# A change to a kernel

A Trainium2 kernel in raw Bass. Each change is traced through the code before it is run; then its result is given, and at the end why.

## The inputs

From the reference program:

~~~python
D_MODEL = 1024
BATCH = 1
SEQ = 512
DEPTH = 2
N_ATTN_HEADS = 8
HEAD_DIM = 64
ATTN_WIDTH = N_ATTN_HEADS * HEAD_DIM
LRU_WIDTH = D_MODEL // 2
LRU_BLOCKS = 8
LRU_BLOCK = LRU_WIDTH // LRU_BLOCKS
LRU_CONV = 4
LRU_C = 8.0
CONV_WIDTH = D_MODEL // 2
CONV_KERNEL = 31
MOBA_BLOCK = 256
MOBA_TOPK = 3
MOBA_QCHUNK = 64
IDX_HEADS = 8
IDX_DIM = 64
DSA_TOPK_MAX = 256
DSA_QCHUNK = 128
REL_BUCKETS = 32
REL_MAX_EXACT = REL_BUCKETS // 2
REL_MAX_DIST = 128
D_FF = 2816
EPS = 1e-6
NEG = -1e30
EVEN_SPLITS = (LRU_WIDTH, LRU_WIDTH, ATTN_WIDTH, ATTN_WIDTH, ATTN_WIDTH)
ODD_SPLITS = (2 * CONV_WIDTH, ATTN_WIDTH, ATTN_WIDTH, ATTN_WIDTH, IDX_HEADS * IDX_DIM, IDX_DIM, IDX_HEADS)
kernel_name = 'hybrid_rglru_moba_conformer_dsa_macaron'
~~~

The reference program's inputs, by name, type and shape:

~~~text
x: float32 [1, 512, 1024]
rel_bias: float32 [32, 8]
ffn1_norm: float32 [2, 1024]
ffn1_w_gate: float32 [2, 1024, 2816]
ffn1_w_up: float32 [2, 1024, 2816]
ffn1_w_down: float32 [2, 2816, 1024]
mix_norm: float32 [2, 1024]
ffn2_norm: float32 [2, 1024]
ffn2_w_gate: float32 [2, 1024, 2816]
ffn2_w_up: float32 [2, 1024, 2816]
ffn2_w_down: float32 [2, 2816, 1024]
ev_w_in: float32 [1, 1024, 2560]
ev_conv_w: float32 [1, 4, 512]
ev_conv_b: float32 [1, 512]
ev_ra_w: float32 [1, 8, 64, 64]
ev_ra_b: float32 [1, 512]
ev_ix_w: float32 [1, 8, 64, 64]
ev_ix_b: float32 [1, 512]
ev_lambda: float32 [1, 512]
ev_q_norm: float32 [1, 64]
ev_k_norm: float32 [1, 64]
ev_w_out: float32 [1, 1024, 1024]
od_w_in: float32 [1, 1024, 3144]
od_dw_w: float32 [1, 31, 512]
od_dw_b: float32 [1, 512]
od_ln_g: float32 [1, 512]
od_ln_b: float32 [1, 512]
od_q_norm: float32 [1, 64]
od_k_norm: float32 [1, 64]
od_w_out: float32 [1, 1024, 1024]
~~~

## The kernel

This version passes the check below. Parts that the changes do not touch are left out, as marked.

~~~python
from contextlib import ExitStack
import numpy as np
import concourse.bass as bass
from concourse import mybir
F32 = mybir.dt.float32
F32R = mybir.dt.float32r
ALU = mybir.AluOpType
ACT = mybir.ActivationFunctionType
AX_X = mybir.AxisListType.X
ds = bass.ds
P = 128
T = 512
TT = T // P
D = 1024
KT = D // P
# ... lines 16 to 23 left out
HD = 64
# ... lines 25 to 52 left out
CONV_UNITS = TE_TAPS // KT
ODD_IN = [3 + CONV_UNITS, 3 + CONV_UNITS, 3 + CONV_UNITS, 3]
EVEN_UNITS = 4 * EVEN_IN + OUT_UNITS
ODD_FIRST = IDX_IN + GLU_IN + CONV_UNITS
ODD_BASE = [ODD_FIRST + sum(ODD_IN[:i]) for i in range(5)]
ODD_UNITS = ODD_BASE[4] + OUT_UNITS
# ... lines 59 to 82 left out
def build(nc, xt_in, w_stream, vec_in, bd_in, relb_in, onehot_in, ident_in, out):
    with ExitStack() as ctx:
        top = [(nc.sbuf_base + 31) // 32 * 32]
        def sb(name, shape, dt=F32, at=None):
            size = int(np.prod(shape[1:])) * 4
            if at is None:
                at, top[0] = top[0], top[0] + (size + 31) // 32 * 32
            return nc.alloc_sbuf_tensor_at(name, shape, dt, offset=at)
        def sem(name):
            return ctx.enter_context(nc.semaphore(name))
# ... lines 93 to 96 left out
        w_lo_3rd = sb("w_lo_3rd", [P, UNIT], F32R, at=top[0] - 4 * UNIT)
        w_hi = sb("w_hi", [P, 2, UNIT], F32R)
        w_lo = sb("w_lo", [P, 2, UNIT], F32R)
        a_hi = sb("a_hi", [P, 8 * T], F32R)
        gelu_1_at = top[0] + 7 * T * 4
        a_lo = sb("a_lo", [P, 8 * T], F32R)
        vec = sb("vec", [P, NVEC])
        ident = sb("ident", [P, P])
        ones = sb("ones", [P, P])
        small = sb("small", [P, 8])
        rcol = sb("rcol", [P, TT])
# ... lines 108 to 124 left out
        v_hi = sb("v_hi", [P, 2, TT, 3 * HD], F32R)
        v_lo = sb("v_lo", [P, 2, TT, 3 * HD], F32R)
        hstd = sb("hstd", [P, 16])
# ... lines 128 to 132 left out
        pt_hi = sb("pt_hi", [P, TT, T], F32R)
        pt_lo = sb("pt_lo", [P, TT, T], F32R)
# ... lines 135 to 141 left out
        gelu = [sb("gelu_0", [P, T])[:, :], sb("gelu_1", [P, T], at=gelu_1_at)[:, :]]
# ... lines 143 to 150 left out
        wi = sb("wi", [P, TT * HEADS])[:, :]
# ... lines 152 to 156 left out
        branch_sum = c_pad[0][:, 0:T]
# ... lines 158 to 169 left out
        ps_t = ctx.enter_context(nc.psum_tensor("ps_t", [P, 2, T], F32))
        ps_unit = ctx.enter_context(nc.psum_tensor("ps_unit", [P, 2, T], F32))
        ps_misc = ctx.enter_context(nc.psum_tensor("ps_misc", [P, T], F32))
        ps_y = ctx.enter_context(nc.psum_tensor("ps_y", [P, T], F32))
# ... lines 174 to 179 left out
        unit_done = sem("unit_done")
# ... lines 181 to 212 left out
        hstd_done = sem("hstd_done")
        hinv_done = sem("hinv_done")
        kn_done = sem("kn_done")
# ... lines 216 to 229 left out
        y_lo_done = sem("y_lo_done")
# ... lines 231 to 240 left out
        sig_i_done = sem("sig_i_done")
# ... lines 242 to 279 left out
        cen_done = sem("cen_done")
        cen_sq_done = sem("cen_sq_done")
        var_mm = sem("var_mm")
        ln_std_done = sem("ln_std_done")
# ... lines 284 to 317 left out
        def _(sp):
# ... lines 319 to 351 left out
            for n in range(ODD_END, ODD_END + RAW):
# ... lines 353 to 355 left out
                else:
                    sp.wait_ge(unit_done, max(m for m in range(ODD_START, ODD_END) if (m - ODD_START) % ODD_RAW == 0) + 1)
# ... lines 358 to 374 left out
        def _(pool):
# ... lines 376 to 401 left out
            constant(1, ones[:, :], 1.0)
            constant(2, small[:, 0:1], EPS)
            constant(3, table[:, T:SKEW], NEG)
            constant(4, head_sel[:, :], 0.0)
            for h in range(2):
                constant(5 + h, head_sel[h * HD:(h + 1) * HD, h:h + 1], 1.0)
            for b, buf in enumerate((v_hi, v_lo)):
                for par in range(2):
                    constant(7 + 2 * b + par, buf[:, par, :, HD:2 * HD].bitcast(F32), 0.0)
            pool.wait_ge(vec_landed, 16)
            for c, name in enumerate(("ev_q", "od_q")):
                nc.gpsimd.tensor_scalar(gq8[:, c:c + 1], gain(name, 0), HD ** -0.5, None, ALU.mult).then_inc(gq_done, 1)
# ... lines 414 to 422 left out
            if "odd" in PHASES:
                for n in range(ODD_START, ODD_START + 3):
                    add_raw(n)
                pool.wait_ge(unit_done, UNIT_BASE[PHASES.index("odd")])
# ... lines 427 to 434 left out
        def _(pe):
# ... lines 436 to 441 left out
            def start_unit(n, is_first=False):
                if in_odd(n):
                    k = n - ODD_START
                    pe.wait_ge(w_hi_done, n + 1)
                    pe.wait_ge(lo_landed[k % ODD_RAW], 16 * (k // ODD_RAW + 1))
                    lo_of_unit[0] = odd_lo(n)
                else:
                    pe.wait_ge(w_lo_done, n + (1 - after_odd[0]))
                    lo_of_unit[0] = None
                if not is_first:
                    pe.wait_ge(unit_read, n - 1)
            def blocks(s, ks, rhs_hi, rhs_lo, nk=KT, wait=None):
                lo = w_lo[:, s, :] if lo_of_unit[0] is None else lo_of_unit[0]
                for k in ks:
                    if wait:
                        wait(k)
                    w = slice(k * P, (k + 1) * P)
                    mm = product(ps_unit[:, s, :], w_hi[:, s, w], lo[:, w], rhs_hi(k), rhs_lo(k),
                                 k == 0, k == nk - 1)
                return mm
            def of_x(hi):
                return (lambda k: xs_hi[:, k, :]) if hi else (lambda k: xs_lo[:, k, :])
            def of_a(hi):
                buf = a_hi if hi else a_lo
                return lambda k: buf[:, k * T:(k + 1) * T]
            def first_units(i):
                n = UNIT_BASE[i]
                start_unit(n, is_first=n < 2)
                blocks(n % 2, range(KT), of_x(1), of_x(0),
                       wait=lambda k: pe.wait_ge(x_lo_done, KT * i + k + 1)).then_inc(unit_done, 1)
                pe.wait_ge(const_done, 2)
                pe.wait_ge(acc_done, KT * (i + 1))
                for t in range(TT):
                    mm = pe.matmul(ps_misc[:, t:t + 1], acc[:, t * P:(t + 1) * P], ones[:, 0:1], start=True, stop=True)
                mm.then_inc(ssq_done, 1)
                n += 1
                start_unit(n, is_first=n < 2)
                blocks(n % 2, range(KT // 2), of_x(1), of_x(0))
# ... lines 480 to 488 stand in the diff
                first_units(i)
                for k in (2, 3):
                    x_unit(n0 + k, (n0 + k) % 2)
                if i == 0:
                    pe.wait_ge(c_landed, 16 * 4)
                    pe.matmul(ps_y[0:HEADS, :], relb, onehot, start=True, stop=True).then_inc(table_mm, 1)
                n, tile = n0, tile0
                for g, tiles in enumerate(GROUPS):
                    with pe.Fori(1 if g == 0 else 0, tiles // 2) as it:
                        for k in range(4):
                            x_unit(it * 4 + (n + k), (n0 + k) % 2)
                    n, tile = n + 2 * tiles, tile + tiles
                    with pe.Fori(0, KT // 4) as it:
                        for k in range(4):
                            start_unit(it * 4 + (n + k))
                            blocks((n0 + k) % 2, range(tiles), of_a(1), of_a(0), nk=tiles,
                                   wait=lambda f: pe.wait_ge(a_lo_done, tile - tiles + f + 1) if k == 0 else None
                                   ).then_inc(unit_done, 1)
                    n += KT
# ... lines 508 to 523 stand in the diff
            def spread_k(a):
                pe.wait_ge(kdiag_done, a + 1)
                pe.wait_ge(v_lo_done, a + 1)
                for t in range(TT):
                    b = slice(t * P, (t + 1) * P)
                    mm = pe.matmul(ps_misc[:, b], diag[:, b], ident[:, :], start=True, stop=True)
                mm.then_inc(kbc_done, 1)
            def score(a, r):
                R, h, n = 8 * a + r, r // 4, (r % 4 + 1) * P
                if r == 0:
                    pe.wait_ge(k_lo_done, a + 1)
                    pe.wait_ge(q_lo_done, a + 1)
                if R >= 2:
                    pe.wait_ge(*scores_read((R - 2) // 8, (R - 2) % 8))
                f, t = slice(h * HD, (h + 1) * HD), slice(n - P, n)
                product(ps_s[:, R % 2, 0:n], q_hi[f, a % 2, t], q_lo[f, a % 2, t], k_hi[f, a % 2, 0:n],
                        k_lo[f, a % 2, 0:n], True, True).then_inc(score_done, 1)
            def turn(a, r):
                R = 8 * a + r
                pe.wait_ge(prob_done, R + 1)
                if R >= 2:
                    pe.wait_ge(pt_lo_done, R - 1)
                for j in range(r % 4 + 1):
                    mm = pe.transpose(ps_t[:, R % 2, j * P:(j + 1) * P], probs[:, R % 2, j * P:(j + 1) * P], ident[:, :])
                mm.then_inc(turned_done, 1)
            def weigh(a, h):
                pe.wait_ge(pt_lo_done, 8 * a + 4 * h + 4)
                if h == 0 and a < 4:
# ... lines 552 to 557 stand in the diff
                                 pt_hi[:, j, j * P:T], pt_lo[:, j, j * P:T], h == 0 and j == 0, h == 1 and j == TT - 1)
                mm.then_inc(pv_done, 1)
            def attend(a, p, first):
                if p == 0 and not first:
                    weigh(a - 1, 1)
                if p == 3:
                    weigh(a, 0)
                for r in (2 * p - 2, 2 * p - 1):
                    if r >= 0:
                        turn(a, r)
                if p < 4:
                    score(a, 2 * p)
                    score(a, 2 * p + 1)
            def lru_gate(j, which):
                if which == 0:
                    pe.wait_ge(xc_lo_done, j + 1)
                    if j:
                        pe.wait_ge(y_lo_done, j)
                    pe.wait_ge(bd_lo_done, 1)
                else:
                    pe.wait_ge(sig_r_done, j + 1)
                product(ps_y[:, :], bdr_hi[:, which, j, :], bdr_lo[:, which, j, :], xc_hi[:, :], xc_lo[:, :],
                        True, True).then_inc(gate_r_done if which == 0 else gate_i_done, 1)
            def out_blocks(ps, n, at, i, ks, first, last):
                for p, k in enumerate(ks):
                    if n == out_base(i) and k < 4:
                        pe.wait_ge(l_lo_done, k + 1 if PHASES[i] == "even" else 4 + k + 1)
                    w, y = slice((at + p) * P, (at + p + 1) * P), slice(k * T, (k + 1) * T)
                    lo = odd_lo(n) if in_odd(n) else w_lo[:, n % 2, :]
                    mm = product(ps, w_hi[:, n % 2, w], lo[:, w], a_hi[:, y], a_lo[:, y],
                                 first and p == 0, last and p == len(ks) - 1)
                return mm
            def mix_out(i, a):
# ... lines 591 to 594 left out
                for u in range(5):
                    if is_even and u == 1:
                        lru_gate(3, 0)
# ... lines 598 to 602 left out
                    if is_even and u == 1:
                        lru_gate(3, 1)
                    if u < SPLIT_TILES:
# ... lines 606 to 609 left out
                        pe.wait_ge(y_lo_done, a)
                        out_blocks(ps_unit[:, m % 2, :], m, len(early) - 1, i, early[-1:], False, True).then_inc(unit_done, 1)
# ... lines 612 to 617 left out
                pe.wait_ge(y_lo_done, a + 1)
                m = n + SPLIT_TILES
                for d in range(SPLIT_TILES):
                    out_blocks(late_bank(i, d), m, d * len(late_ks), i, late_ks, True, True).then_inc(
                        late(i, d, late_done, unit_done)[0], 1)
                for m in range(n + SPLIT_TILES + 1, n + OUT_UNITS):
                    if m > n + SPLIT_TILES + 1:
                        start_unit(m)
                        out_blocks(ps_unit[:, m % 2, :], m, 0, i, early, True, False)
                    out_blocks(ps_unit[:, m % 2, :], m, len(early), i, late_ks, False, True).then_inc(unit_done, 1)
            def even(i):
                n0 = UNIT_BASE[i]
                for it in range(4):
                    for u in range(5):
# ... lines 632 to 654 stand in the diff
                n = (t + 1) * P
                if q == 0:
                    pe.wait_ge(qi_lo_done, 4)
                    pe.wait_ge(ki_landed, 32)
                if q >= 2:
                    pe.wait_ge(relu_done, q - 1)
                else:
                    pe.wait_ge(scaled_q_done, 32)
                f = slice(h % 2 * HD, h % 2 * HD + HD)
                qi = slice((4 + h // 2) * T + t * P, (4 + h // 2) * T + (t + 1) * P)
                product(ps_s[:, q % 2, 0:n], a_hi[f, qi], a_lo[f, qi], ki_hi[f, 0:n], ki_lo[f, 0:n],
                        True, True).then_inc(idx_done, 1)
            def odd(i):
                n0 = UNIT_BASE[i]
                first_units(i)
                for u in range(IDX_IN):
                    n = n0 + GLU_FIRST + u
                    x_unit(n, n % 2)
                    if u == 2:
                        pe.wait_ge(unit_read, n0 + GLU_FIRST + 1)
                        pe.wait_ge(rstd_done, i + 1)
                        for t in range(TT):
                            mm = pe.transpose(ps_misc[:, t * P:(t + 1) * P], t0[:, t * P:(t + 1) * P], ident[:, :])
                        mm.then_inc(wi_turned, 1)
                for m in range(GLU_FIRST, GLU_IN):
                    n, q = n0 + IDX_IN + m, FIRST_ROW[m]
                    start_unit(n)
                    for part, rows in enumerate(ROWS_AFTER[m]):
                        mm = blocks(n % 2, (2 * part, 2 * part + 1), of_x(1), of_x(0))
                        if part == 3:
                            mm.then_inc(unit_done, 1)
                        for _ in range(rows):
                            index_row(q)
                            q += 1
                for c in range(CONV_UNITS):
                    conv_unit(0, c, n0 + IDX_IN + GLU_IN + c)
# ... lines 691 to 720 stand in the diff
                    pe.wait_ge(kn_done, 7)
                    pe.matmul(ps_misc[:, :], ones[:, :], branch_sum, start=True, stop=True).then_inc(mean_mm, 1)
                if u == 2:
# ... lines 724 to 730 stand in the diff
                    pe.wait_ge(ln_diag_done, 1)
                    pe.wait_ge(unit_read, out_base(PHASES.index("odd")) - 1)
                    pe.matmul(ps_norm, ones[:, :], branch_diag, start=True, stop=True).then_inc(ln_bc_done, 1)
            for i, phase in enumerate(PHASES):
                {"ffn": ffn, "even": even, "odd": odd}[phase](i)
        @block.scalar
        def _(act):
            def minus_hi(n):
                k = n - ODD_START
                act.wait_ge(odd_landed[k % ODD_RAW], 16 * (k // ODD_RAW + 1))
                act.wait_ge(unit_done, n - 2)
                act.activation(odd_lo(n), raw[:, ODD_SLOT[k % ODD_RAW], :], ACT.Copy, scale=-1.0).then_inc(minus_hi_done, 1)
            def odd_hi(n):
                if n == ODD_START:
                    minus_hi(n)
                act.wait_ge(unit_done, n - 1)
# ... lines 747 to 750 left out
            def split_hi(n, slot, s, is_first=False):
# ... lines 752 to 759 left out
                if not is_first:
                    act.wait_ge(unit_done, n - 1)
# ... lines 762 to 764 left out
            def split_x(i, d):
                act.activation(xs_hi[:, d, :], xt_tile(d), ACT.Copy, scale=gain("norm", i * KT + d)).then_inc(x_hi_done, 1)
# ... lines 767 to 769 left out
            def norm_std(i):
                act.wait_ge(ssq_done, i + 1)
                act.activation(small[:, 1:1 + TT], ps_misc[:, 0:TT], ACT.Sqrt, bias=small[:, 0:1],
                               scale=1.0 / D).then_inc(std_done, 1)
# ... lines 774 to 776 left out
            def hidden_hi(n, j):
                act.wait_ge(unit_read, n + 1)
                act.activation(a_hi[:, ds(j * T, T)], t2[:, :], ACT.Copy).then_inc(a_hi_done, 1)
# ... lines 780 to 808 left out
                    n += KT
            def square_q(a, n, m):
                act.wait_ge(unit_read, n + 1)
                if a:
                    act.wait_ge(hssq_done, a)
                act.activation(sqb[:, m, :], (t0, t1)[m][:, :], ACT.Square).then_inc((q_sq_done, k_sq_done)[m], 1)
            def q_high(a):
                if a >= 2:
                    act.wait_ge(score_done, 8 * (a - 1))
                act.activation(q_hi[:, a % 2, :], t0[:, :], ACT.Copy, scale=gq8[:, a // 4:a // 4 + 1]).then_inc(q_hi_done, 1)
            def head_std(a):
# ... lines 820 to 826 stand in the diff
                    act.wait_ge(pv_done, 2 * (a - 1))
                v = ps_misc[:, :].rearrange("p (t f) -> p t f", f=P)
                for h in range(2):
                    ins = act.activation(v_hi[:, a % 2, :, 2 * h * HD:2 * h * HD + HD], v[:, :, h * HD:(h + 1) * HD], ACT.Copy)
                ins.then_inc(v_hi_done, 1)
            def k_high(a):
                act.wait_ge(kn_done, a + 1)
                if a >= 2:
                    act.wait_ge(score_done, 8 * (a - 1))
                act.activation(k_hi[:, a % 2, :], t1[:, :], ACT.Copy).then_inc(k_hi_done, 1)
            def scale_scores(a, r):
# ... lines 838 to 845 left out
                act.activation(probs[:, R % 2, 0:n], ps_s[:, R % 2, 0:n], ACT.Copy,
                               scale=hinv[:, a % 2, c:c + 1]).then_inc(scaled_q_done, 1)
            def exp(a, r):
# ... lines 849 to 851 left out
                act.activation(p, p, ACT.Exp, scale=-1.0, bias=negmax[:, R % 2:R % 2 + 1], accum_out=rowsum[:, R % 2:R % 2 + 1]).then_inc(exp_done, 1)
# ... lines 853 to 857 left out
            def y_high(a):
                act.wait_ge(pv_done, 2 * (a + 1))
                act.activation(a_hi[:, (4 + a % 4) * T:(5 + a % 4) * T], ps_y[:, :], ACT.Copy).then_inc(y_hi_done, 1)
            def attend(a, p, first):
                if p == 0 and not first:
                    y_high(a - 1)
                for r in (2 * p - 2, 2 * p - 1):
                    if r >= 0:
                        pt_high(a, r)
                if p < 4:
                    scale_scores(a, 2 * p)
                    scale_scores(a, 2 * p + 1)
                    exp(a, 2 * p)
# ... lines 871 to 882 stand in the diff
                    k_high(a)
            def gate_sigmoid(j, which):
                act.wait_ge((gate_r_done, gate_i_done)[which], j + 1)
                act.activation((ra, ri)[which], ps_y[:, :], ACT.Sigmoid,
                               bias=gain(("ra_b", "ix_b")[which], j)).then_inc((sig_r_done, sig_i_done)[which], 1)
            def lru(j, u, n):
                if 0 <= j < 4:
                    if u == 1:
                        act.wait_ge(sig_r_done, j + 1)
                        act.activation(half[:, :], ra, ACT.Tanh, scale=c8[:, j:j + 1]).then_inc(tanh_done, 1)
                        act.wait_ge(tanh_done, j + 1)
                        act.activation(ra, ra, ACT.Exp, scale=c8[:, 4 + j:5 + j]).then_inc(decay_done, 1)
                        act.wait_ge(decay_done, j + 1)
                        act.activation(hh, ra, ACT.Square).then_inc(sqa_done, 1)
                    if u == 2:
                        act.wait_ge(mult2_done, j + 1)
                        act.activation(half[:, :], half[:, :], ACT.Sqrt).then_inc(mult_done, 1)
                        g = gelu[j % 2]
                        act.activation(g, g, ACT.Gelu_apprx_tanh).then_inc(gelu_done, 1)
                    if u == 3:
                        act.wait_ge(ly_done, j + 1)
                        act.activation(a_hi[:, j * T:(j + 1) * T], hh, ACT.Copy).then_inc(l_hi_done, 1)
# ... lines 905 to 907 left out
            def prepare(step):
                if step == 0:
                    act.activation(bdr_hi[:, :, :, :].rearrange("p a b c -> p (a b c)"), bd_raw, ACT.Copy).then_inc(bd_hi_done, 1)
                    act.wait_ge(table_mm, 1)
                    act.activation(table[:, 0:T], ps_y[0:HEADS, :], ACT.Copy).then_inc(table_done, 1)
# ... lines 913 to 935 left out
                    act.wait_ge(*late(i, d, late_read, unit_read))
                    split_x(i + 1, d)
            def even(i):
                n0 = UNIT_BASE[i]
                for it in range(4):
                    for u in range(5):
                        n = n0 + 5 * it + u
                        if it and u == 1:
                            gate_sigmoid(it - 1, 0)
                        split_hi(n + 2, (n + 2) % RAW, (n + 2) % 2)
                        if it and u == 1:
# ... lines 947 to 952 stand in the diff
                        lru(it - 1, u, n)
                mix_out(i, 3)
            def index_row(q):
                n = (2 + q // HEADS) * P
                act.wait_ge(idx_done, q + 1)
                if q >= 2:
                    act.wait_ge(isc_done, q - 1)
                act.activation(relu[q % 2][:, 0:n], ps_s[:, q % 2, 0:n], ACT.Relu).then_inc(relu_done, 1)
            def odd(i):
                n0 = UNIT_BASE[i]
                for m in range(GLU_FIRST):
# ... lines 964 to 968 left out
                for u in range(IDX_IN):
                    n = n0 + GLU_FIRST + u
                    split_hi(n + 2, (n + 2) % RAW, (n + 2) % 2)
                    if u == 0:
                        conv_high(0)
                        act.wait_ge(unit_read, n + 1)
                        act.activation(ki_hi[0:HD, :], t0[0:HD, :], ACT.Copy).then_inc(ki_hi_done, 1)
                        act.wait_ge(ki_lo_done, 1)
                        act.dma_start(ki_hi[HD:P, :].bitcast(F32), ki_hi[0:HD, :].bitcast(F32)).then_inc(ki_landed, 16)
                        act.dma_start(ki_lo[HD:P, :].bitcast(F32), ki_lo[0:HD, :].bitcast(F32)).then_inc(ki_landed, 16)
                    else:
                        act.wait_ge(unit_read, n + 1)
                        act.activation(a_hi[:, (3 + u) * T:(4 + u) * T], t1[:, :], ACT.Copy).then_inc(qi_hi_done, 1)
# ... lines 982 to 987 left out
                        glu_gate(m, n)
                    if m == 4:
                        conv_high(1)
                for n in range(n0 + IDX_IN + GLU_IN, n0 + ODD_FIRST):
                    split_hi(n + 2, (n + 2) % RAW, (n + 2) % 2)
                for it in range(4):
                    for u in range(5):
                        n = n0 + ODD_BASE[it] + u
                        if u < ODD_IN[it]:
                            split_hi(n + 2, (n + 2) % RAW, (n + 2) % 2)
                        if u == 1 and it in (1, 2):
# ... lines 999 to 1006 stand in the diff
                mix_out(i, 7)
            def glu_gate(m, n):
                act.wait_ge(unit_read, n + 1)
                act.activation(t2[:, :], t2[:, :], ACT.Sigmoid).then_inc(glu_sig_done, 1)
            def conv_high(j):
                act.wait_ge(glu_done, j + 1)
                if j < 2:
                    act.wait_ge(pad_done, 5)
                at = j % 2 * 2 * T
                act.activation(a_hi[:, at:at + T + DW_TAPS - 1], c_pad[j], ACT.Copy).then_inc(c_hi_done, 1)
            def conv_norm(u):
                if u == 1:
                    for c in range(4):
                        act.wait_ge(cen_done, c + 1)
# ... lines 1021 to 1027 stand in the diff
                if u == 4:
                    for c in range(5):
                        if c < 4:
                            act.wait_ge(scaled_done, c + 1)
                            act.activation(cv[c], cv[c], ACT.Silu, bias=gain("ln_b", c)).then_inc(cy_done, 1)
                        if c:
                            act.wait_ge(cy_done, c)
                            act.activation(a_hi[:, (c - 1) * T:c * T], cv[c - 1], ACT.Copy).then_inc(l_hi_done, 1)
            act.dma_start(vec[:, :], vec_in).then_inc(vec_landed, 16)
            act.dma_start(xt_tile(0), xt_in[0]).then_inc(x_landed[0], 16)
            act.wait_ge(vec_landed, 16)
            for d in range(KT):
# ... lines 1040 to 1045 left out
            act.activation(sp[:, 4:8], sp[:, 0:4], ACT.Exp, scale=-1.0).then_inc(spe_done, 1)
# ... lines 1047 to 1051 left out
        def _(dve):
# ... lines 1053 to 1072 left out
            ident_4 = ident[:, :].rearrange("p (o c) -> p o c", o=1).to_broadcast([P, TT, P])
            def blocks_of(x):
                return x.rearrange("p (t c) -> p t c", c=P)
            def column_4(x):
                return x.rearrange("p (t o) -> p t o", o=1).to_broadcast([P, TT, P])
            def norm_diag(i):
                dve.wait_ge(std_done, i + 1)
                dve.reciprocal(rcol[:, :], small[:, 1:1 + TT]).then_inc(rcol_done, 1)
# ... lines 1081 to 1083 left out
                dve.tensor_tensor(blocks_of(diag[:, :]), ident_4, column_4(rcol[:, 0:TT]), ALU.mult).then_inc(diag_done, 1)
            def norm_rstd(i):
                dve.wait_ge(rbc_done, i + 1)
                dve.tensor_copy(rstd[:, :], ps_misc[:, :]).then_inc(rstd_done, 1)
                dve.wait_ge(rstd_done, i + 1)
                dve.tensor_scalar(half[:, :], rstd[:, :], 0.5, None, ALU.mult).then_inc(half_done, 1)
            def gate(n, s, tile):
                dve.wait_ge(unit_done, n + 1)
# ... lines 1092 to 1094 left out
            def up(n, s, tile):
                dve.wait_ge(unit_done, n + 1)
# ... lines 1097 to 1100 left out
            def hidden_lo(j, tile):
                dve.wait_ge(a_hi_done, tile + 1)
                dve.tensor_tensor(a_lo[:, ds(j * T, T)], t2[:, :], a_hi[:, ds(j * T, T)].bitcast(F32),
# ... lines 1104 to 1117 left out
            def add_down(n, s, d, x_count):
                dve.wait_ge(unit_done, n + 1)
# ... lines 1120 to 1147 left out
            def q_scaled(a, n):
                dve.wait_ge(unit_done, n + 1)
# ... lines 1150 to 1156 left out
            def k_scaled(a, n):
                dve.wait_ge(unit_done, n + 1)
# ... lines 1159 to 1161 left out
            def v_scaled(a, n):
                dve.wait_ge(unit_done, n + 1)
# ... lines 1164 to 1166 left out
            def head_inv(a):
                dve.wait_ge(hstd_done, a + 1)
# ... lines 1169 to 1171 left out
                dve.reciprocal(hinv[:, a % 2, :], hstd[:, :]).then_inc(hinv_done, 1)
# ... lines 1173 to 1175 left out
                inv = hinv[:, a % 2, 2 * TT:].rearrange("p (c o) -> p c o", o=1).to_broadcast([P, 2 * TT, HD])
                dve.tensor_copy(diag[:, :].rearrange("p (c f) -> p c f", f=HD), inv).then_inc(kdiag_done, 1)
            def k_normed(a):
                dve.wait_ge(kbc_done, a + 1)
                dve.scalar_tensor_tensor(t1[:, :], t1[:, :], gain("ev_k" if a < 4 else "od_k", 0), ps_misc[:, :],
                                         ALU.mult, ALU.mult).then_inc(kn_done, 1)
            def k_low(a):
                dve.wait_ge(k_hi_done, a + 1)
                dve.tensor_tensor(k_lo[:, a % 2, :], t1[:, :], k_hi[:, a % 2, :].bitcast(F32), ALU.subtract).then_inc(k_lo_done, 1)
            def v_low(a):
                dve.wait_ge(v_hi_done, a + 1)
                v = ps_misc[:, :].rearrange("p (t f) -> p t f", f=P)
                for h in range(2):
                    w = slice(2 * h * HD, 2 * h * HD + HD)
                    ins = dve.tensor_tensor(v_lo[:, a % 2, :, w], v[:, :, h * HD:(h + 1) * HD],
# ... lines 1191 to 1224 left out
            def y_low(a):
                dve.wait_ge(y_hi_done, a + 1)
                w = slice((4 + a % 4) * T, (5 + a % 4) * T)
                dve.tensor_tensor(a_lo[:, w], ps_y[:, :], a_hi[:, w].bitcast(F32), ALU.subtract).then_inc(y_lo_done, 1)
# ... lines 1229 to 1235 left out
                    row_bias(a, 2 * p)
                    row_bias(a, 2 * p + 1)
            def attend_end(a, p):
                if p < 4:
                    row_norm(a, 2 * p)
                    row_norm(a, 2 * p + 1)
            def pair_read(a, u, n):
                if u < 3:
                    (q_scaled, k_scaled, v_scaled)[u](a, n)
            def pair_in(a, u):
                if u == 0:
# ... lines 1247 to 1259 stand in the diff
                if j:
                    dve.wait_ge(conv_done, 4 * j)
                dve.tensor_tensor(xr_pad[:, TAPS - 1:TAPS - 1 + T], ps_unit[:, n % 2, :], rstd[:, :], ALU.mult).then_inc(unit_read, 1)
            def lru_conv(j, n):
                dve.wait_ge(unit_read, n + 1)
                if j:
                    dve.wait_ge(ix_done, j)
                for k in range(TAPS):
                    src, w = xr_pad[:, k:k + T], gain("conv_w", TAPS * j + k)
                    if k == 0:
                        dve.tensor_scalar(xc, src, w, gain("conv_b", j), ALU.mult, ALU.add).then_inc(conv_done, 1)
# ... lines 1271 to 1273 left out
            def gate_in(j, n):
                dve.wait_ge(unit_done, n + 1)
# ... lines 1276 to 1278 left out
            def lru_low(j):
                dve.wait_ge(l_hi_done, j + 1)
                dve.tensor_tensor(a_lo[:, j * T:(j + 1) * T], hh, a_hi[:, j * T:(j + 1) * T].bitcast(F32), ALU.subtract).then_inc(l_lo_done, 1)
            def lru(j, u, n):
                if 0 <= j < 4:
# ... lines 1284 to 1286 left out
                    if u == 2:
                        dve.wait_ge(sig_i_done, j + 1)
# ... lines 1289 to 1307 left out
            def mix_out(i, a):
                n = out_base(i)
                for u in range(5):
# ... lines 1311 to 1314 left out
                    if u < SPLIT_TILES:
                        dve.wait_ge(unit_done, n + u + 1)
# ... lines 1317 to 1323 left out
                for d in range(KT):
                    dve.wait_ge(*late(i, d, late_done, unit_done))
# ... lines 1326 to 1332 left out
            def even(i):
# ... lines 1334 to 1337 left out
                for it in range(4):
                    for u in range(5):
                        n = n0 + 5 * it + u
                        if it == 0 and u == 0:
                            split_lo(n + 2, (n + 2) % RAW, (n + 2) % 2)
                            norm_diag(i)
                            norm_rstd(i)
                            dve.wait_ge(half_done, i + 1)
                        pair_read(it, u, n)
                        if u == 3:
                            lru_in(it, n)
                        if u == 4:
# ... lines 1350 to 1355 stand in the diff
                        if it:
                            attend_end(it - 1, u)
                        lru(it - 1, u, n)
                mix_out(i, 3)
            def keep(t):
                start = (2, 5, 9)[t - 1] - (t + 1)
                return isc[:, start * P:(start + t + 1) * P]
            def index_row(q):
                t, h = 1 + q // HEADS, q % HEADS
                w = wi[:, t * HEADS + h:t * HEADS + h + 1]
                dve.wait_ge(relu_done, q + 1)
# ... lines 1367 to 1401 left out
            def glu_in(m, n):
                dve.wait_ge(unit_done, n + 1)
# ... lines 1404 to 1411 left out
            def conv_low(j):
                at = j % 2 * 2 * T
                w = slice(at, at + T + DW_TAPS - 1)
                dve.wait_ge(c_hi_done, j + 1)
                dve.tensor_tensor(a_lo[:, w], c_pad[j], a_hi[:, w].bitcast(F32), ALU.subtract).then_inc(c_lo_done, 1)
            def conv_add(j, c, n):
                dve.wait_ge(unit_done, n + 1)
# ... lines 1419 to 1421 left out
            def conv_norm(u):
# ... lines 1423 to 1425 left out
                if u == 0:
                    dve.wait_ge(dw_done, 4 * VE_TAPS)
                    step(1, dve.tensor_tensor(branch_sum, cv[0], cv[1], ALU.add))
                    step(2, dve.tensor_tensor(branch_sum, branch_sum, cv[2], ALU.add))
                    dve.tensor_tensor(branch_sum, branch_sum, cv[3], ALU.add).then_inc(ln_add_done, 1)
                if u == 1:
                    dve.wait_ge(mean_mm, 1)
                    for c in range(4):
                        dve.scalar_tensor_tensor(cv[c], ps_misc[:, :], -1.0 / (4 * P), cv[c], ALU.mult, ALU.add).then_inc(cen_done, 1)
                if u == 2:
                    dve.wait_ge(cen_sq_done, 4)
                    step(3, dve.tensor_tensor(branch_sum, squares[0], squares[1], ALU.add))
                    step(4, dve.tensor_tensor(branch_sum, branch_sum, squares[2], ALU.add))
                    dve.tensor_tensor(branch_sum, branch_sum, squares[3], ALU.add).then_inc(ln_add_done, 1)
                if u == 3:
                    dve.wait_ge(ln_std_done, 1)
                    dve.reciprocal(rcol[:, :], small[:, 1:1 + TT]).then_inc(ln_rcol_done, 1)
                    dve.wait_ge(ln_rcol_done, 1)
                    dve.tensor_tensor(blocks_of(branch_diag), ident_4, column_4(rcol[:, 0:TT]), ALU.mult).then_inc(ln_diag_done, 1)
# ... lines 1445 to 1448 left out
                if u == 5:
                    for c in range(4):
                        w = slice(c * T, (c + 1) * T)
                        dve.wait_ge(l_hi_done, 4 + c + 1)
                        dve.tensor_tensor(a_lo[:, w], cv[c], a_hi[:, w].bitcast(F32), ALU.subtract).then_inc(l_lo_done, 1)
            def odd(i):
# ... lines 1455 to 1468 left out
                for u in range(IDX_IN):
                    n = n0 + GLU_FIRST + u
                    dve.wait_ge(unit_done, n + 1)
# ... lines 1472 to 1477 left out
                    if u:
                        w = slice((3 + u) * T, (4 + u) * T)
                        dve.wait_ge(qi_hi_done, u)
                        dve.tensor_tensor(a_lo[:, w], t1[:, :], a_hi[:, w].bitcast(F32), ALU.subtract).then_inc(qi_lo_done, 1)
                    else:
                        conv_low(0)
                        dve.wait_ge(ki_hi_done, 1)
                        dve.tensor_tensor(ki_lo[0:HD, :], t0[0:HD, :], ki_hi[0:HD, :].bitcast(F32), ALU.subtract).then_inc(ki_lo_done, 1)
# ... lines 1486 to 1488 left out
                w = ps_misc[:, :].rearrange("p (t f) -> p t f", f=P)[:, :, HD:HD + HEADS]
                dve.tensor_scalar(wi.rearrange("p (t h) -> p t h", h=HEADS), w, (HD ** -0.5) * (HEADS ** -0.5), None,
# ... lines 1491 to 1493 left out
                for m in range(GLU_FIRST, GLU_IN):
                    n, rows = n0 + IDX_IN + m, sum(ROWS_AFTER[m])
                    taps_left, rounds_left = ROW_TAPS.get(m, 0), ROW_ROUNDS.get(m, 0)
                    for q in range(FIRST_ROW[m], FIRST_ROW[m] + rows):
# ... lines 1498 to 1501 left out
                        elif rounds_left:
# ... lines 1503 to 1521 left out
                for it in range(4):
                    for u in range(5):
                        n = n0 + ODD_BASE[it] + u
                        if it == 0 and u == 0:
                            dve.wait_ge(glu_done, 4)
                        if u < 3:
                            pair_read(4 + it, u, n)
                        elif u < ODD_IN[it]:
                            conv_add(it + 1, u - 3, n)
                        if u < ODD_IN[it]:
                            split_lo(n + 2, (n + 2) % RAW, (n + 2) % 2)
                        if it == 0 and u < len(PAIR_ROUNDS):
                            for _ in range(PAIR_ROUNDS[u]):
                                cut_round(rounds)
# ... lines 1536 to 1545 stand in the diff
                        if it == 3 and u in (1, 2):
                            conv_norm(u + 1)
                        if it < 3:
                            for _ in range(PAIR_TAPS[it][u]):
                                tap()
                        if it == 2 and u == 4:
                            dve.wait_ge(unit_read, n + 1)
                            conv_norm(0)
                        if it == 3 and u == 3:
                            conv_norm(4)
                mix_out(i, 7)
            dve.wait_ge(const_done, 10)
# ... lines 1558 to 1581 left out
def out_units(w, phase):
    ks = list(EARLY[phase] + LATE[phase])
    blocks = columns(w, 0, KT).reshape(KT, P, KT, P)[:, :, ks]
    first = np.zeros((SPLIT_TILES + 1, P, KT, P), np.float32)
    n = len(EARLY[phase])
    first[:SPLIT_TILES, :, :n] = blocks[:SPLIT_TILES, :, :n]
    for d in range(SPLIT_TILES):
        first[-1, :, d * (KT - n):(d + 1) * (KT - n)] = blocks[d, :, n:]
    return [first.reshape(SPLIT_TILES + 1, P, UNIT), blocks[SPLIT_TILES:].reshape(-1, P, UNIT)]
# ... lines 1591 to 1597 left out
def lay_out(a):
# ... lines 1599 to 1608 left out
    kiwi[:, :HD + HEADS] = odd[:, 3072:3072 + HD + HEADS]
# ... lines 1610 to 1615 left out
    for i in range(4):
        units += pair(odd, (1024, 1536, 2048), i)
        if ODD_IN[i] > 3:
# ... lines 1619 to 1632 left out
    for g, name in enumerate(("ev_ra_w", "ev_ix_w")):
        for b in range(8):
            at = slice(b % 2 * 64, b % 2 * 64 + 64)
            bd[at, g, b // 2, at] = a[name][0, b]
# ... lines 1637 to 1659 left out
~~~

## The check

Each version is built for the chip and then run in the instruction-level simulator with its race detector on. The run must end, and the outputs must be finite and agree with the reference within bounds. A version can fail by a data race, a semaphore race, a deadlock, NaN or inf, wrong values, a read of memory that it has not written, or a refusal by the build. The simulator fills memory that was never written with NaN and refuses most reads of bytes that still belong to an earlier tile. The race detector takes semaphore waits and drains, with what follows from them, as order. Queue order serves between TensorE's matmuls and transposes, except in the row-tile case below; on another engine it does not order a compute instruction's write after an earlier compute instruction's read, whatever the distance. It also counts as data races, when nothing orders them, two engines on one PSUM bank and 32-partition quadrant, reads included; two matmuls from different row tiles of one tiling mode into one bank and quadrant; and two Pool instructions in which different Q7 cores both read or both write the same 16 partitions, the cores being counted from each operand's start partition. A wait on an engine's compute instruction covers its earlier compute instructions. Most reads of SBUF or PSUM bytes last written under another tensor's name are refused, padding included.

## Change 1, to the kernel above

~~~diff
--- before.py
+++ after.py
@@ -480,9 +480,14 @@
                 pe.wait_ge(diag_done, i + 1)
                 pe.matmul(ps_misc[:, :], ones[:, :], diag[:, :], start=True, stop=True).then_inc(rbc_done, 1)
                 blocks(n % 2, range(KT // 2, KT), of_x(1), of_x(0)).then_inc(unit_done, 1)
-            def x_unit(n, s):
+            def x_unit(n, s, between=None):
                 start_unit(n)
-                blocks(s, range(KT), of_x(1), of_x(0)).then_inc(unit_done, 1)
+                if between:
+                    blocks(s, range(KT // 2), of_x(1), of_x(0))
+                    between()
+                    blocks(s, range(KT // 2, KT), of_x(1), of_x(0)).then_inc(unit_done, 1)
+                else:
+                    blocks(s, range(KT), of_x(1), of_x(0)).then_inc(unit_done, 1)
             def ffn(i):
                 n0, tile0 = UNIT_BASE[i], FFN_BASE[i]
                 after_odd[0] = ODD_UNITS if n0 >= ODD_END else 0
@@ -508,16 +513,21 @@
             def head_ssq(a):
                 pe.wait_ge(q_sq_done, a + 1)
                 pe.wait_ge(k_sq_done, a + 1)
-                if a:
-                    pe.wait_ge(kn_done, a)
+                if 0 < a < 4:
+                    pe.wait_ge(sig_i_done, a)
+                elif a:
+                    pe.wait_ge(y_lo_done, max(4, a - 1))
                 for m in range(2):
                     for t in range(TT):
-                        mm = pe.matmul(ps_misc[:, (m * TT + t) * 2:(m * TT + t) * 2 + 2],
+                        mm = pe.matmul(ps_y[:, (m * TT + t) * 2:(m * TT + t) * 2 + 2],
                                        sqb[:, m, t * P:(t + 1) * P], head_sel[:, :], start=True, stop=True)
                 mm.then_inc(hssq_done, 1)
             def turn_v(a, n):
                 pe.wait_ge(unit_read, n + 1)
-                pe.wait_ge(hstd_done, a + 1)
+                if a:
+                    pe.wait_ge(kn_done, a)
+                if a == 7:
+                    pe.wait_ge(cen_done, 4)
                 for t in range(TT):
                     mm = pe.transpose(ps_misc[:, t * P:(t + 1) * P], t2[:, t * P:(t + 1) * P], ident[:, :])
                 mm.then_inc(vt_done, 1)
@@ -552,6 +562,8 @@
                     pe.wait_ge(sig_i_done, a + 1)
                 elif h == 0:
                     pe.wait_ge(y_lo_done, a)
+                if h == 0 and a % 4 < 3:
+                    pe.wait_ge(hstd_done, a + 2)
                 for j in range(TT):
                     w = slice(h * HD, h * HD + P)
                     mm = product(ps_y[:, j * P:T], v_hi[:, a % 2, j, w], v_lo[:, a % 2, j, w],
@@ -632,23 +644,19 @@
                         n = n0 + 5 * it + u
                         if it == 0 and u == 0:
                             first_units(i)
-                        elif it and u == 1:
-                            start_unit(n)
-                            blocks(n % 2, range(KT // 2), of_x(1), of_x(0))
-                            lru_gate(it - 1, 0)
-                            blocks(n % 2, range(KT // 2, KT), of_x(1), of_x(0)).then_inc(unit_done, 1)
-                        elif it or u > 1:
+                        elif u == 0:
                             x_unit(n, n % 2)
+                        elif u == 1 and it:
+                            x_unit(n, n % 2, lambda: lru_gate(it - 1, 0))
+                            lru_gate(it - 1, 1)
+                        elif u == 2:
+                            x_unit(n, n % 2, lambda: head_ssq(it))
+                        elif u == 3:
+                            x_unit(n, n % 2, lambda: turn_v(it, n0 + 5 * it + 2))
+                        elif u == 4:
+                            x_unit(n, n % 2, lambda: spread_k(it))
                         if it:
-                            if u == 1:
-                                lru_gate(it - 1, 1)
                             attend(it - 1, u, it == 1)
-                        if u == 2:
-                            head_ssq(it)
-                        if u == 3:
-                            turn_v(it, n0 + 5 * it + 2)
-                        if u == 4:
-                            spread_k(it)
                 mix_out(i, 3)
             def index_row(q):
                 t, h = 1 + q // HEADS, q % HEADS
@@ -691,30 +699,37 @@
                 for it in range(4):
                     for u in range(5):
                         n = n0 + ODD_BASE[it] + u
-                        if u < 3:
+                        if u < 2:
                             x_unit(n, n % 2)
-                        elif u < ODD_IN[it]:
-                            conv_unit(it + 1, u - 3, n)
+                        elif u == 2:
+                            x_unit(n, n % 2, lambda: head_ssq(4 + it))
+                        elif it < 3 and u == 3:
+                            conv_unit(it + 1, 0, n, lambda: turn_v(4 + it, n0 + ODD_BASE[it] + 2))
+                        elif it < 3 and u == 4:
+                            conv_unit(it + 1, 1, n, lambda: spread_k(4 + it))
                         if it == 3 and u == 3:
                             pe.wait_ge(ln_std_done, 1)
                         if it:
                             attend(4 + it - 1, u, it == 1)
                         if it == 3:
                             conv_norm(u)
-                        if u == 2:
-                            head_ssq(4 + it)
-                        if u == 3:
-                            turn_v(4 + it, n0 + ODD_BASE[it] + 2)
-                        if u == 4:
-                            spread_k(4 + it)
+                        if it == 3 and u == 3:
+                            turn_v(7, n0 + ODD_BASE[it] + 2)
+                        if it == 3 and u == 4:
+                            spread_k(7)
                 mix_out(i, 7)
-            def conv_unit(j, c, n):
+            def conv_unit(j, c, n, between=None):
                 start_unit(n)
                 if c == 0:
                     pe.wait_ge(c_lo_done, j + 1)
                 at = j % 2 * 2 * T + KT * c
-                blocks(n % 2, range(KT), lambda k: a_hi[:, at + k:at + k + T], lambda k: a_lo[:, at + k:at + k + T]
-                       ).then_inc(unit_done, 1)
+                hi, lo = lambda k: a_hi[:, at + k:at + k + T], lambda k: a_lo[:, at + k:at + k + T]
+                if between:
+                    blocks(n % 2, range(KT // 2), hi, lo)
+                    between()
+                    blocks(n % 2, range(KT // 2, KT), hi, lo).then_inc(unit_done, 1)
+                else:
+                    blocks(n % 2, range(KT), hi, lo).then_inc(unit_done, 1)
             def conv_norm(u):
                 if u == 0:
                     pe.wait_ge(ln_add_done, 1)
@@ -724,7 +739,7 @@
                     pe.wait_ge(ln_add_done, 2)
                     pe.wait_ge(y_lo_done, 6)
                     for t in range(TT):
-                        mm = pe.matmul(ps_y[:, t:t + 1], branch_sum[:, t * P:(t + 1) * P], ones[:, 0:1], start=True, stop=True)
+                        mm = pe.matmul(ps_y[:, 16 + t:17 + t], branch_sum[:, t * P:(t + 1) * P], ones[:, 0:1], start=True, stop=True)
                     mm.then_inc(var_mm, 1)
                     pe.wait_ge(cen_done, 4)
                 if u == 3:
@@ -820,7 +835,7 @@
                 act.wait_ge(hssq_done, a + 1)
                 if a:
                     act.wait_ge(hinv_done, a)
-                act.activation(hstd[:, :], ps_misc[:, 0:16], ACT.Sqrt, bias=small[:, 0:1], scale=1.0 / HD).then_inc(hstd_done, 1)
+                act.activation(hstd[:, :], ps_y[:, 0:16], ACT.Sqrt, bias=small[:, 0:1], scale=1.0 / HD).then_inc(hstd_done, 1)
             def v_high(a):
                 act.wait_ge(vt_done, a + 1)
                 if a >= 2:
@@ -871,12 +886,12 @@
                     exp(a, 2 * p + 1)
             def pair_in(a, u, n):
                 if u == 0:
-                    square_q(a, n, 0)
                     q_high(a)
-                if u == 1:
-                    square_q(a, n, 1)
                 if u == 2:
                     head_std(a)
+            def pair_first(a, u, n):
+                if u < 2:
+                    square_q(a, n, u)
                 if u == 3:
                     v_high(a)
                 if u == 4:
@@ -947,6 +962,7 @@
                             gate_sigmoid(it - 1, 1)
                         if it == 0 and u == 0:
                             norm_std(i)
+                        pair_first(it, u, n)
                         if it:
                             attend(it - 1, u, it == 1)
                         pair_in(it, u, n)
@@ -999,8 +1015,12 @@
                             conv_high(it + 1)
                         if it == 3 and u == 1:
                             conv_norm(u)
+                        if it < 3 or u < 3:
+                            pair_first(4 + it, u, n)
                         if it:
                             attend(4 + it - 1, u, it == 1)
+                        if it == 3 and u > 2:
+                            pair_first(7, u, n)
                         pair_in(4 + it, u, n)
                         if it == 3 and u > 1:
                             conv_norm(u)
@@ -1021,7 +1041,7 @@
                         act.activation(squares[c], cv[c], ACT.Square).then_inc(cen_sq_done, 1)
                 if u == 2:
                     act.wait_ge(var_mm, 1)
-                    act.activation(small[:, 1:1 + TT], ps_y[:, 0:TT], ACT.Sqrt, bias=small[:, 0:1], scale=1.0 / (4 * P)).then_inc(ln_std_done, 1)
+                    act.activation(small[:, 1:1 + TT], ps_y[:, 16:16 + TT], ACT.Sqrt, bias=small[:, 0:1], scale=1.0 / (4 * P)).then_inc(ln_std_done, 1)
                 if u == 3:
                     act.wait_ge(ln_bc_done, 1)
                     act.activation(branch_inv, ps_norm, ACT.Copy).then_inc(ln_inv_done, 1)
@@ -1247,13 +1267,15 @@
                     q_low(a)
                 if u == 2:
                     head_inv(a)
+                if u == 4:
+                    k_low(a)
+            def pair_first(a, u):
                 if u == 3:
                     v_low(a)
                 if u == 4:
                     if 0 < a < 4:
                         lru_low(a - 1)
                     k_normed(a)
-                    k_low(a)
             def lru_in(j, n):
                 dve.wait_ge(unit_done, n + 1)
                 dve.wait_ge(pad_done, 1)
@@ -1350,6 +1372,7 @@
                             gate_in(it, n)
                         if it or u:
                             split_lo(n + 2, (n + 2) % RAW, (n + 2) % 2)
+                        pair_first(it, u)
                         if it:
                             attend(it - 1, u, it == 1)
                         pair_in(it, u)
@@ -1536,10 +1559,14 @@
                                 rounds += 1
                         if it == 3 and u == 1:
                             conv_norm(u)
+                        if it < 3:
+                            pair_first(4 + it, u)
                         if it:
                             attend(4 + it - 1, u, it == 1)
                         if u == 1 and it in (1, 2):
                             conv_low(it + 1)
+                        if it == 3:
+                            pair_first(7, u)
                         pair_in(4 + it, u)
                         if it:
                             attend_end(4 + it - 1, u)
~~~

### Trace

1. The hunks in order.
   - `x_unit` gains `between`, called between k 0..3 and 4..7 of a `ps_unit` group.
   - `head_ssq` writes `ps_y[:, 0:16]` in place of `ps_misc[:, 0:16]`. Its wait becomes `sig_i_done` or `y_lo_done`.
   - `turn_v` (`ps_misc`) drops `hstd_done` and takes `kn_done, a`, plus `cen_done, 4` for a = 7.
   - `weigh` (`ps_y`) adds `hstd_done, a + 2` at h = 0 when a % 4 < 3.
   - PE `even` and `odd`: `head_ssq`, `turn_v` and `spread_k` move inside units, ahead of `attend`. `turn_v(7)` and `spread_k(7)` stay after it.
   - `conv_unit` gains `between`.
   - `conv_norm(2)` on PE writes `ps_y[:, 16:20]` instead of columns 0..3.
   - ACT `head_std` reads `ps_y[:, 0:16]`. `pair_first` takes `square_q`, `v_high` and `k_high` ahead of `attend`.
   - ACT `conv_norm(2)` reads `ps_y[:, 16:20]`.
   - DVE `pair_first` takes `v_low`, `lru_low` and `k_normed`; `k_low` stays in `pair_in`.

2. Does `between` break an open accumulation? The unit accumulates in a `ps_unit` bank, while the helpers write `ps_y` or `ps_misc`, which are other tensors. `blocks` keeps `k == 0` and `k == nk - 1` as start and stop, so the halves still form one group. The `first_units` code has the same structure with `rbc`. Nothing is lost here.

3. Is `ps_y` free when `head_ssq` writes it?
   - a = 0: `q_sq_done` and `k_sq_done` 1 come from ACT after its `table` read of `ps_y`, and a wait covers earlier ACT work.
   - a = 1: the last user is `lru_gate(0, 1)`, read by the ACT sigmoid that makes `sig_i_done` 1. The wait is `sig_i_done, 1`. At a = 3 it is 3, from gate 2. Both fit.
   - a = 4 and 5: the wait is `y_lo_done` 4. `weigh(4, 0)` comes only at it = 1, u = 3, after `head_ssq(5)`. The contents of `late_bank` are left out, so they are not judged.
   - a = 6: `weigh(4, 1)` at it = 2, u = 0 ends pair 4, and `y_lo_done` 5 follows its read. a = 7: the value is 6, covering pair 5. This agrees.

4. Who overwrites `ps_y` after `head_ssq(a)`, and is `head_std(a)` finished by then? The read is `act.activation(hstd[:, :], ps_y[:, 0:16], ...)`.
   - a = 0: the next writer is `lru_gate(0, 0)` at it = 1. PE has passed `spread_k(0)` by then, whose `kdiag_done` 1 follows `hstd_done` 1.
   - a = 1: the next writer is `weigh(0, 0)` at u = 3, which waits `hstd_done, 2`.
   - a = 5 and 6: `weigh(4, 0)` waits 6 and `weigh(5, 0)` waits 7.
   - a = 7: `weigh(6, 0)` waits 8, but that is at u = 3. Another `ps_y` writer sits at u = 2, namely `conv_norm(2)`. Step 8 takes it.

5. `ps_misc` for `turn_v`. The cycle is `turn_v(a)`, the `v_high` and `v_low` reads, `spread_k(a)` (which waits `v_lo_done, a + 1`), the `k_normed` read, then `kn_done` a + 1. `turn_v(a + 1)` waits exactly that count. For a = 0, `unit_read` comes from DVE after its `rstd` copy out of `ps_misc`. For a = 7 the mean is there too, and `cen_done, 4` closes its four DVE reads.

6. Can the moved waits form a cycle? Trips it = 1, u = 1..4 are followed.
   - The u = 2 unit needs `k_sq_done` 2. ACT makes it at u = 1 in `pair_first`, after `split_hi`, which waits for the u = 1 unit. It also needs `sig_i_done` 1, from the same ACT step.
   - At u = 2, ACT reaches `head_std(1)` after `attend(0, 2)`, and PE has issued scores 4 and 5 before the `hstd_done` wait of u = 3.
   - At u = 3, `turn_v(1)` needs `kn_done` 1 and the DVE read of V, both earlier. ACT's `v_high(1)` stands ahead of its `attend(0, 3)`.
   - At u = 4, `spread_k(1)` needs `kdiag_done` 2 (DVE u = 2) and `v_lo_done` 2 (DVE u = 3, before attention). `k_normed` then needs only `kbc_done`; `lru_low(0)` needs `l_hi_done` 1, from ACT at u = 3.
   - In the last odd trip, PE, ACT and DVE all place the pair 7 work after attention at u = 3 and 4, so their orders match. No cycle shows.

7. Does the split of helpers disturb t0, t1, K or Q? `q_high` still reads t0 at u = 0, with `q_low` after it. `k_high(a)` waits `kn_done, a + 1`, and `k_low` follows through `k_hi_done`. K slot a % 2 is guarded by `score_done, 8 * (a - 1)`, which at a = 2 is 8: all the rows of pair 0. `v_high(2)` needs `pv_done` 2, from `weigh(0, 1)` at it = 2, u = 0. These hold.

8. Now it = 3, u = 2 of `odd`. The PE order is:
   - `x_unit` with `head_ssq(7)`, which writes `ps_y[:, 0:16]` and makes `hssq_done` 8;
   - `attend(6, 2)`: turns 2 and 3, scores 4 and 5;
   - `conv_norm(2)`: `pe.wait_ge(ln_add_done, 2)`, `pe.wait_ge(y_lo_done, 6)`, then the matmuls into `ps_y[:, 16 + t:17 + t]`.

   The ACT order is `attend(6, 2)` (`pt_high` 2 and 3, `scale_scores` 4 and 5, `exp` 4 and 5), then `head_std(7)` reading `ps_y[:, 0:16]`, then `conv_norm(2)`, which waits `var_mm`.

   Does anything put the ACT read before the PE write? `ln_add_done` 2 comes from DVE at u = 1, through `cen_sq_done` 4 from ACT at u = 1. `y_lo_done` 6 belongs to pair 5, whose `y_high(5)` is at ACT u = 0. The turns wait on `prob_done` for rows 2 and 3, and the scores wait on `scores_read` of rows 2 and 3 of pair 6. All of these precede ACT's `exp` of rows 4 and 5, hence also `head_std(7)`. The whole `u == 2` block is printed, and it has no `hstd_done` wait. In the other direction, `head_std(7)` waits only `hssq_done` and `hinv_done`, and `var_mm` is waited on after the read.

9. Do disjoint columns excuse it? Columns 0..15 and 16..19 are both in the single 2 KiB bank of `ps_y`, on all 128 partitions. The Trainium skill's PSUM page says that a TensorE write and a ScalarE read of one bank and quadrant collide even at disjoint columns. The check counts this as a data race. Moving the variance to columns 16..19 saves the values but gives no order. Previously `head_ssq` used `ps_misc`, so this pair of accesses did not exist.

10. Weighing. No earlier fault was found in the even phase, and no cycle. The access left open is ACT's `head_std(7)` read of `ps_y` against PE's variance matmuls in `conv_norm(2)`, unordered on every schedule. The forecast is a data race by PSUM bank at it = 3, u = 2 of `odd`; the left-out lines of `late_bank` remain a smaller doubt.

Verdict before the run: it fails with a data race (chance of passing: 6 in 100).

### Result

The version failed with a data race.

~~~text
PsumBankConflict: PSUM bank conflict (core 0): Activation READ(ps_y) and the earlier PE WRITE(ps_y) both use PSUM bank 7, partitions 0-31, and nothing orders them: the earlier instruction is PE instruction #6903 and engine Activation is only synchronized with PE instructions through #6899.
Prior Instruction I-5775 :  PE Matmult out=[dt.float32@ps_y_set+19:[[512, 128], [1, 1]]] in=[dt.float32@ones_60_set:[[128, 128], [1, 1]], dt.float32@c_pad0_105_set+384:[[542, 128], [1, 128]]] start_tensor_calc=True stop_tensor_calc=True tile_size=(128, 128) tile_position=(0, 0)  update:S[var_mm]++1
Current Instruction I-9120 : ACT Activation wait:S[hinv_done]>=7 out=[dt.float32@hstd_82_set:[[16, 128], [1, 16]]] in=[dt.float32@ps_y_set:[[512, 128], [1, 16]], dt.float32@small_61_set:[[8, 128], [1, 1]], 0.015625, 0] func=ActivationFunctionType.Sqrt  update:S[hstd_done]++1
~~~

## Trying a fix

Step 8 found this: PE #6903, the last variance matmul (`ps_y` column 19), against ACT's `head_std(7)` read, ACT being synchronized only through PE #6899. `conv_norm(2)` on PE must wait for `hstd_done` 8; the other printed `ps_y` writers are already ordered.

~~~diff
--- before.py
+++ after.py
@@ -739,4 +739,5 @@
                     pe.wait_ge(ln_add_done, 2)
                     pe.wait_ge(y_lo_done, 6)
+                    pe.wait_ge(hstd_done, 8)
                     for t in range(TT):
                         mm = pe.matmul(ps_y[:, 16 + t:17 + t], branch_sum[:, t * P:(t + 1) * P], ones[:, 0:1], start=True, stop=True)
~~~

The count 8 is made by `head_std(7)`, so its read ends before the variance matmuls start. That read needs `hssq_done` 8, `hinv_done` 7 and ACT's attention rows, whose scores and turns PE has already issued; ACT's `var_mm` wait and DVE's `ln_std_done` wait stand later, so no cycle shows. A second conflict in pair 7 or `mix_out`, hidden by the first, is the remaining risk and looks small. Chance of passing: 90 in 100.

The patched version passed the check.

The patched version passed, so the simulator finds the read of `ps_y` ordered before the variance matmuls, and no second conflict or deadlock behind it; it was not run on a chip. The patch cures the fault and keeps every reordering of the change. It gives up only the freedom of PE's variance matmuls to run before `head_std(7)` has finished.

## Why change 1 failed

The deciding rule is that two engines on one PSUM bank and quadrant need an order between them, whatever the columns; it stands in the check's text and on the Trainium skill's PSUM page. Before the change `head_std` read `ps_misc` while the variance lay in `ps_y`, another bank. A run on a chip could go wrong too: that page gives `PSUM_COLLISION` and wrong read data when the accesses overlap. Whether they overlap in time on a chip was not run.

The trace in hindsight. Steps 8 and 9 decided it and hold: step 8 by listing the PE waits between `head_ssq(7)` and the variance matmuls, but for the turns' `pt_lo_done`, which comes from DVE at u = 1, step 9 by the bank rule. The doubt about the left-out `late_bank` lines (steps 3 and 10) is settled for the simulator by the patched version, which keeps all the reorderings. The verdict did not rest on it.

To carry over. When a short-lived result moves to another PSUM bank, take its write and its read in turn, list every access by a different engine to the same bank and quadrant, reads included, and find for each pair an order in one direction or the other; disjoint columns give no order between engines.
